# Fused pre-norm sparse and dilated attention layer with output projection and residual

A Trainium2 kernel in raw Bass, and a series of changes to it. Each change is traced through the code, then its result is given.

The kernel streams weight chunks from HBM through the slots of `raw`; the activation engine rounds each pair into a high part, the vector engine subtracts to get the low part, and the tensor engine accumulates the products in PSUM. Between those pairs the same engines, with GpSimd adding the squares, run the pre-norm statistics, the rotary angles, the attention units and the gated mixing. The output projection then runs over eight column chunks of 512, with squares summed per chunk for the post norm. A closing section computes the inverse root for each of the two token tiles, scales the rows, adds the residual and stores the result in pieces. Every engine has its own instruction stream, and named semaphores with counted waits order them.

## The inputs

The reference program's inputs, by name, type and shape:

~~~text
x: float32 [1, 256, 4096]
positions: int32 [1, 256]
pre_norm_w: float32 [1, 4096]
post_norm_w: float32 [1, 4096]
w_in: float32 [1, 4096, 15408]
b_gate: float32 [1, 48]
cmp_pe_k: float32 [1, 32, 128]
cmp_pe_v: float32 [1, 32, 128]
cmp_wk1: float32 [1, 4096, 256]
cmp_wk2: float32 [1, 256, 128]
cmp_wv1: float32 [1, 4096, 256]
cmp_wv2: float32 [1, 256, 128]
w_out: float32 [1, 4096, 4096]
~~~

## The kernel

This version passes the check below. Parts that the changes do not touch are left out, as marked.

~~~python
import math
from contextlib import ExitStack
import concourse.bass as bass
import numpy as np
from concourse import mybir
from concourse.alu_op_type import AluOpType as ALU
F32 = mybir.dt.float32
F32R = mybir.dt.float32r
I32 = mybir.dt.int32
ACT = mybir.ActivationFunctionType
AX = mybir.AxisListType
P = 128
D_MODEL, SEQ, HEAD = 4096, 256, 128
TILES = SEQ // P
KB = D_MODEL // P
PAIRS = KB // 2
NC = 512
GROUPS = 4
HPG = 4
N_HEADS = 16
N_GATE = 3 * N_HEADS
CMP_LEN, CMP_STRIDE, CMP_HIDDEN = 32, 16, 256
N_CMP = SEQ // CMP_STRIDE - 1
CMP_PAD = 16
ROW_STEP = 32
SCALE = HEAD ** -0.5
EPS = 1e-6
NEG = -1e30
ROPE_THETA = 10000.0
RAW_SLOTS, SPLIT_SLOTS, LEAD = 4, 4, 3
HELD = 6
WARM_UP = 6
_SIZES = [2048, 2048, N_GATE] + [512] * 6 + [2048] * 4
QA, ZA, GA, KC, VC, KSL, VSL, KW, VW, QB, KBC, VB, ZB = [sum(_SIZES[:i]) for i in range(13)]
C_KSL, C_VSL = 0, 1
C_KC, C_VC, C_VW = 2, 3, 4
C_KW, C_CMP, C_QA0 = 5, 6, 7
STARTERS = 2
C_A = 8
C_B = C_A + 2 * GROUPS - 1
C_OUT = C_B + 4 * GROUPS
N_OUT = D_MODEL // NC
FILL_KSL, FILL_HIDDEN, FILL_GATE, FILL_KW, FILL_KC, FILL_VC, FILL_A = 4, 6, 7, (8, 10), 9, 11, 12
FILLS_A, FILLS_FINAL = 11, 2
FILL_B = FILL_A + GROUPS * (FILLS_A + FILLS_FINAL) - FILLS_FINAL
FILLS_B = FILLS_FINAL + 2 + 2 + 3
FILL_LAST = FILL_B + GROUPS * FILLS_B
UNITS_A, UNITS_B = 7, 3
UNIT_B = GROUPS * UNITS_A
UNITS = [(0, 0, 4), (1, 0, 2), (1, 2, 2)]
SQUARE_STEPS = [3, 4, 5] + [STARTERS * n for n in range(3, PAIRS)]
XT_PIECES = [(0, 1), (1, 2), (2, 4)] + [(k, k + 4) for k in range(4, KB, 4)]
VECTOR_PIECES = [[(0, 1024), (1024, 2048), (2048, 3072), (3072, 3584), (3584, 4096)],
                 [(1536, 1792), (1792, 2304), (2304, 2816), (2816, 3584), (3584, 4096)]]
TENSOR_PIECES = [(0, 512), (512, 1024), (1024, 1536)]
TRANSFERS = sum(len(v) for v in VECTOR_PIECES) + len(TENSOR_PIECES)
MASK_COLS = 128 + 384 + 384
CONST_COLS = MASK_COLS + 2 * CMP_PAD + TILES + 64 + 2 * CMP_LEN + N_GATE + 1
def beside(n, j):
    return 2 * n + j
def build(nc, x, x_t, positions, norm_cols, consts, w_in, w1, w2, post_w, w_out, out):
    ctx = ExitStack()
    with ctx:
        at = [1152]
        def sb(name, shape, dt=F32, offset=None):
            size = 4 * math.prod(shape[1:])
            where = at[0] if offset is None else offset
            if offset is None:
                at[0] += (size + 31) // 32 * 32
            t = nc.alloc_sbuf_tensor_at(name, shape, dt, offset=where)
            return t, where
        x_parts, _ = sb("x_parts", [P, KB, 2, SEQ], F32R)
        x_hi, x_lo = x_parts[:, :, 0, :], x_parts[:, :, 1, :]
        mix_t, region = sb("mix_t", [P, KB, SEQ])
        xt_raw, _ = sb("xt_raw", [P, KB, SEQ], offset=region)
        flat, _ = sb("flat", [P, CMP_LEN, 2, 2, GROUPS * CMP_PAD], F32R, offset=region)
        y, _ = sb("y", [P, TILES, D_MODEL], offset=region)
        raw, _ = sb("raw", [P, RAW_SLOTS, 2, NC])
        w_parts, _ = sb("w_parts", [P, 2, SPLIT_SLOTS, 2, NC], F32R)
        w_hi, w_lo = w_parts[:, 0, :, :, :], w_parts[:, 1, :, :, :]
        k_t, late = sb("k_t", [P, 2, HPG, SEQ])
        v_tok, _ = sb("v_tok", [P, 2, TILES, NC])
        qraw_t, q_off = sb("qraw_t", [P, HPG, SEQ])
        qrot_t, _ = sb("qrot_t", [P, HPG, SEQ])
        probs, p_off = sb("probs", [P, 4, NC])
        x_tok, _ = sb("x_tok", [P, TILES, D_MODEL], offset=late)
        blocks, _ = sb("blocks", [P, 2, HPG, N_CMP, CMP_STRIDE], offset=p_off)
        gate_raw, _ = sb("gate_raw", [P, KB, N_GATE], offset=q_off)
        probs_t, pt_off = sb("probs_t", [P, 2, NC])
        mixed, _ = sb("mixed", [P, TILES, NC])
        held_14, _ = sb("held_14", [P, 2, 2, NC], F32R, offset=pt_off)
        wpost, _ = sb("wpost", [P, 2, NC])
        gate_w, _ = sb("gate_w", [P, KB, 2 * N_GATE], F32R, offset=pt_off)
        tok_a, tok_off = sb("tok_a", [P, TILES, NC])
        tok_b, _ = sb("tok_b", [P, TILES, NC])
        held_15, _ = sb("held_15", [P, 2, 2, NC], F32R, offset=tok_off)
        held = {PAIRS - 2: held_14, PAIRS - 1: held_15}
        rot, _ = sb("rot", [P, TILES, NC])
        rot_tmp, _ = sb("rot_tmp", [P, NC])
        cst, _ = sb("cst", [P, CONST_COLS])
        pos_i, _ = sb("pos_i", [P, TILES], I32)
        pos_f, _ = sb("pos_f", [P, TILES])
        trig, _ = sb("trig", [P, 2, TILES, 64])
        turns, vc_off = sb("turns", [P, 2, TILES, 64])
        w2_sb, _ = sb("w2_sb", [P, 2, 2, P])
        halves, _ = sb("halves", [P, 2, CMP_HIDDEN])
        fold, _ = sb("fold", [P, 64])
        hidden, _ = sb("hidden", [P, CMP_HIDDEN])
        gelu, _ = sb("gelu", [P, CMP_HIDDEN])
        gelu_rows, _ = sb("gelu_rows", [P, 2, GROUPS, HPG * ROW_STEP], offset=p_off)
        vc, _ = sb("vc", [P, GROUPS, HPG, HEAD], offset=vc_off)
        at[0] = vc_off + 4 * GROUPS * HPG * HEAD
        kc_t, _ = sb("kc_t", [P, GROUPS * CMP_PAD])
        gates, _ = sb("gates", [P, TILES, N_HEADS, 3])
        rows_c, _ = sb("rows_c", [P, TILES, HPG, ROW_STEP])
        probs_c = rows_c[:, :, :, 0:CMP_PAD]
        negmax, _ = sb("negmax", [P, 4, HPG])
# ... lines 118 to 120 left out
        cstat, _ = sb("cstat", [P, 4, TILES, HPG])
        stat, _ = sb("stat", [P, 8, TILES])
        scl, _ = sb("scl", [P, 2, TILES])
        ssq, _ = sb("ssq", [P, 2, TILES])
        ssum, _ = sb("ssum", [P, TILES])
        junk, _ = sb("junk", [P, NC])
        gate_sum = junk[0:2 * N_GATE, 0:SEQ]
        assert at[0] <= nc.sbuf_usable_end, at[0]
        norm_w, _ = sb("norm_w", [P, KB])
        assert at[0] <= nc.sbuf_usable_end, at[0]
        col = 0
        square_sum = rot[:, 0, :].rearrange("p (k t) -> p k t", k=2)
        squares = [tok_a[:, i, :].rearrange("p (k t) -> p k t", k=2) for i in range(2)]
        def const(width):
            nonlocal col
            col += width
            return cst[:, col - width:col]
# ... lines 138 to 145 left out
        def psum(name, shape):
            return ctx.enter_context(nc.psum_tensor(name, shape, F32))
# ... lines 148 to 153 left out
        def sem(name):
            return ctx.enter_context(nc.semaphore(name))
        raw_landed = [sem(f"raw_landed{i}") for i in range(RAW_SLOTS)]
        norm_landed = sem("norm_landed")
        first_landed = [sem(f"first_landed{i}") for i in range(STARTERS)]
        first_hi = sem("first_hi")
        first_lo = sem("first_lo")
# ... lines 161 to 180 left out
        scores_done = sem("scores_done")
        scores_free = sem("scores_free")
        max_ready = sem("max_ready")
        exp_done = sem("exp_done")
        recip_done = sem("recip_done")
        weight_done = sem("weight_done")
        probs_ready = sem("probs_ready")
        heads_done = sem("heads_done")
        rope_muls = sem("rope_muls")
        rope_subs = sem("rope_subs")
        rope_done = sem("rope_done")
        ez_ready = sem("ez_ready")
        silu_step = sem("silu_step")
        mix_ready = sem("mix_ready")
        chain = sem("chain")
        angles_ready = sem("angles_ready")
        trig_ready = sem("trig_ready")
        squares_done = sem("squares_done")
        squares_added = sem("squares_added")
        sumsq_done = sem("sumsq_done")
        gatew_step = sem("gatew_step")
        gate_done = sem("gate_done")
        gate_moved = sem("gate_moved")
        var_ready = sem("var_ready")
        rms_ready = sem("rms_ready")
        stats_ready = sem("stats_ready")
        root_done = sem("root_done")
        bias_ready = sem("bias_ready")
        flat_zeroed = sem("flat_zeroed")
        flat_step = sem("flat_step")
        gate_exp = sem("gate_exp")
        rows_zeroed = sem("rows_zeroed")
        rows_ready = sem("rows_ready")
        vc_zeroed = sem("vc_zeroed")
        cmp_step = sem("cmp_step")
        halves_ready = sem("halves_ready")
        gelu_step = sem("gelu_step")
        gelu_ready = sem("gelu_ready")
        tanh_done = sem("tanh_done")
        y_square = sem("y_square")
        y_scaled = sem("y_scaled")
        ssum_done = sem("ssum_done")
        y_added = sem("y_added")
        diag_ready = sem("diag_ready")
        y_summed = sem("y_summed")
        y_moved = sem("y_moved")
        final_ready = sem("final_ready")
        last_tile0 = sem("last_tile0")
        out_done = sem("out_done")
        block = ctx.enter_context(nc.Block())
        w_in_v = w_in.rearrange("(k p) c -> p k c", p=P)
        w1_v = w1.rearrange("(k p) c -> p k c", p=P)
        w_out_v = w_out.rearrange("(k p) c -> p k c", p=P)
        x_v = x.rearrange("(t p) d -> p t d", p=P)
        xt_v = x_t.rearrange("(k p) t -> p k t", p=P)
        out_v = out.rearrange("(t p) d -> p t d", p=P)
        def lag(v):
            return not isinstance(v, int) or v > 0
        def starter(n, j):
            return STARTERS * n + j
        @block.sync
        def _(sp):
            def load_pair(src, c, n, col, width=NC):
                first = sp.snap(col) if not isinstance(col, int) else col
                if lag(16 * c + n - RAW_SLOTS + 1):
                    sp.wait_ge(lo_ready, 16 * c + (n - RAW_SLOTS + 1))
                sp.dma_start(raw[:, n % RAW_SLOTS, :, 0:width],
                             src[:, 2 * n:2 * n + 2, bass.ds(first, width)]
                             ).then_inc(raw_landed[n % RAW_SLOTS], 16)
            def load_chunk(src, c, col, width=NC, start=0):
                for n in range(start, PAIRS):
                    load_pair(src, c, n, col, width)
# ... lines 253 to 302 left out
            def load_residual(col):
                first = sp.snap(col) if not isinstance(col, int) else col
                for t in range(TILES):
                    sp.dma_start(x_tok[:, t, bass.ds(first, NC)], x_v[:, t, bass.ds(first, NC)]
                                 ).then_inc(xres_landed, 16)
            def load_post(j, c, col):
                first = sp.snap(col)
                sp.wait_ge(acc0_free, c - 1)
                sp.wait_ge(acc1_free, c - 1)
                sp.dma_start(wpost[:, j, :], post_w[0:1, bass.ds(first, NC)].broadcast_to([P, NC])
                             ).then_inc(wpost_landed[j], 16)
# ... lines 314 to 329 left out
        def _(pool):
            for n in range(1, PAIRS):
                pool.wait_ge(squares_done, n + 1)
                if n > 1:
                    pool.wait_ge(squares_added, n - 1)
                nc.gpsimd.tensor_tensor(square_sum, square_sum, squares[n % 2], ALU.add).then_inc(squares_added, 1)
            pool.wait_ge(sumsq_done, 1)
            pool.wait_ge(x_ready, PAIRS)
# ... lines 338 to 378 left out
        def _(pe):
# ... lines 380 to 413 left out
            def transpose4(src, fill):
                if fill is not None:
                    pe.wait_ge(tr_free, fill)
                for b in range(4):
                    last = nc.tensor.transpose(trans[:, b * P:(b + 1) * P], src[:, b * P:(b + 1) * P], ident)
                last.then_inc(tr_done, 1)
            def rotated(t, tile_no, fill):
                pe.wait_ge(rope_done, tile_no + 1)
                transpose4(rot[:, t, :], fill)
            def unit_scores(u, unit, q_t, keys, fills):
                t, h0, nh = UNITS[u]
                pe.wait_ge(tr_free, fills)
                pe.wait_ge(scores_free, unit)
                nk = P * (t + 1)
                for i in range(nh):
                    last = nc.tensor.matmul(scores[:, i * nk:(i + 1) * nk], q_t[:, h0 + i, t * P:(t + 1) * P],
                                            keys(h0 + i, nk), start=True, stop=True)
                last.then_inc(scores_done, 1)
            def unit_transpose(slot, unit, fill):
                pe.wait_ge(probs_ready, unit + 1)
                transpose4(probs[:, slot, :], fill)
            def unit_values(u, slot, values, fill, first, last_one):
                t, h0, nh = UNITS[u]
                pe.wait_ge(tr_free, fill + 1)
                for i in range(nh):
                    for b in range(t + 1):
                        blk = i * (t + 1) + b
                        last = nc.tensor.matmul(heads[:, t, (h0 + i) * P:(h0 + i + 1) * P],
                                                probs_t[:, slot % 2, blk * P:(blk + 1) * P], values(h0 + i, b),
                                                start=(first and blk == 0), stop=(last_one and b == t),
                                                skip_group_check=True)
                return last
# ... lines 446 to 500 left out
            def final(n, fill, tiles_mixed):
                if n in (6, 10):
                    t = (n - 6) // 4
                    pe.wait_ge(mix_ready, tiles_mixed + t + 1)
                    transpose4(mixed[:, t, :], fill + t)
# ... lines 506 to 594 left out
            def attention_a_chunk(c, g, fill, unit, tiles_rotated):
                for n in range(PAIRS):
                    attention_a(n, c, g, fill, unit, tiles_rotated)
                    gemm_pair(c, n, 1)
# ... lines 599 to 627 left out
            for t in range(TILES):
                for n in range(PAIRS - HELD, PAIRS):
                    gemm_pair(C_OUT + N_OUT - 1, n, 1, tiles=(t,), late=held.get(n))
            pe.wait_ge(xres_landed, 16 * TILES * N_OUT)
            for (c, end), bank in zip(TENSOR_PIECES, sum_banks):
                nc.tensor.matmul(bank, ident, x_tok[:, 1, c:end], start=True, stop=False)
# ... lines 634 to 638 left out
        def _(act):
# ... lines 640 to 644 left out
            def split(c, n, width=NC):
                act.wait_ge(raw_landed[n % RAW_SLOTS], 16 * (PAIRS // RAW_SLOTS * c + n // RAW_SLOTS + 1))
                if lag(16 * c + n - SPLIT_SLOTS + 1):
                    act.wait_ge(weights_used, 16 * c + (n - SPLIT_SLOTS + 1))
                nc.scalar.activation(w_hi[:, n % SPLIT_SLOTS, :, 0:width], raw[:, n % RAW_SLOTS, :, 0:width],
                                     ACT.Copy).then_inc(hi_ready, 1)
            def evacuate(c, parity, dst, scale):
                act.wait_ge(weights_used, PAIRS * (c + 1))
                nc.scalar.activation(dst, acc[:, parity, 0, :], ACT.Copy, scale=scale).then_inc(acc0_free, 1)
            def take_fill(fill, dst, src=None, scale=1.0):
                act.wait_ge(tr_done, fill + 1)
                src = trans[:, :].rearrange("p (h t) -> p h t", h=HPG) if src is None else src
                nc.scalar.activation(dst, src, ACT.Copy, scale=scale).then_inc(tr_free, 1)
            def exp_unit(u, slot, unit):
                t, h0, nh = UNITS[u]
                nk = P * (t + 1)
                act.wait_ge(max_ready, unit + 1)
                for i in range(nh):
                    p = probs[:, slot, i * nk:(i + 1) * nk]
                    last = nc.scalar.activation(p, p, ACT.Exp, bias=negmax[:, slot, i:i + 1],
                                                accum_out=den[:, slot, i:i + 1])
                last.then_inc(exp_done, 1)
            def exp_z(t, c, tile_no):
                act.wait_ge(acc0_free if t == 0 else acc1_free, c)
                nc.scalar.activation(mixed[:, t, :], tok_b[:, t, :], ACT.Exp, scale=-1.0).then_inc(ez_ready, 1)
            r0, rq0 = scl[:, 0, 0:1], scl[:, 1, 0:1]
            def square_pair(n):
                if n == 0:
                    out = square_sum
                else:
                    out = squares[n % 2]
                    if n > 2:
                        act.wait_ge(squares_added, n - 2)
                nc.scalar.activation(out, xt_raw[:, 2 * n:2 * n + 2, :], ACT.Square).then_inc(squares_done, 1)
            def first_split(p, kk):
                act.wait_ge(first_landed[p] if kk == 0 else raw_landed[p], 16)
                nc.scalar.activation(w_hi[:, p, kk, :], raw[:, p, kk, :], ACT.Copy
                                     ).then_inc(first_hi if kk == 0 else hi_ready, 1)
            def x_block(n):
                for k in (2 * n, 2 * n + 1):
                    if n == 0:
                        first_split(0, k)
                    if k == 0:
                        act.wait_ge(norm_landed, 16)
                    act.wait_ge(xt_landed[[i for i, (a, b) in enumerate(XT_PIECES) if a <= k < b][0]], 16)
                    nc.scalar.activation(x_hi[:, k, :], xt_raw[:, k, :], ACT.Copy, scale=norm_w[:, k:k + 1]
                                         ).then_inc(xhi_ready, 1)
            for p in range(STARTERS * PAIRS + LEAD):
                n = p // STARTERS
                if p == STARTERS * PAIRS + LEAD - 1:
                    act.wait_ge(stats_ready, 1)
                    act.wait_ge(weights_used, STARTERS * PAIRS - 1)
                    nc.scalar.activation(tok_b[:, 0, :], acc[:, 1, 0, :], ACT.Copy, scale=r0).then_inc(acc0_free, 1)
                if n < PAIRS and p % STARTERS == 0:
                    x_block(n)
# ... lines 700 to 706 left out
                if p == STARTERS * PAIRS:
                    act.wait_ge(angles_ready, 1)
                    nc.scalar.activation(trig[:, :, :, :], trig[:, :, :, :], ACT.Sin).then_inc(trig_ready, 1)
                    act.wait_ge(var_ready, 1)
                    nc.scalar.activation(stat[:, 2, :], stat[:, 1, :], ACT.Sqrt).then_inc(root_done, 1)
            evacuate(C_VSL, 0, v_tok[:, 0, 0, :], r0)
            for n in range(LEAD, PAIRS + LEAD):
# ... lines 714 to 724 left out
            for p in range(LEAD, 2 * PAIRS + LEAD):
# ... lines 726 to 728 left out
                if p == 2 * PAIRS + LEAD - 1:
                    act.wait_ge(weights_used, 16 * C_KW + beside(PAIRS - 1, 0) + 1)
                    nc.scalar.activation(tok_a[:, 0, :], acc[:, 0, 0, :], ACT.Copy, scale=r0).then_inc(acc0_free, 1)
                split(C_KW, p)
            for n in range(LEAD, PAIRS + LEAD):
# ... lines 734 to 775 left out
            def mixing_frame(c, tiles_mixed):
                evacuate(c - 1, 1, tok_b[:, 0, :], r0)
                for n in range(LEAD, PAIRS + LEAD):
                    split(c, n)
                    if n - LEAD in (0, 1):
                        exp_z(n - LEAD, c, tiles_mixed + n - LEAD)
                evacuate(c, 0, tok_a[:, 0, :], rq0)
# ... lines 783 to 787 left out
            with act.Fori(0, GROUPS) as g:
                mixing_frame(C_B + 4 * g, 2 * (GROUPS - 1) + 2 * g)
                for j in range(2):
                    for n in range(LEAD, PAIRS + LEAD):
# ... lines 792 to 795 left out
                        split(C_B + 1 + j + 4 * g, n)
                    evacuate(C_B + 1 + j + 4 * g, (j + 1) % 2, tok_a[:, 0, :] if j == 0 else v_tok[:, 0, 0, :], r0)
                for n in range(LEAD, PAIRS + LEAD):
                    at = n - LEAD
# ... lines 800 to 806 left out
            def square(n, parity):
                act.wait_ge(weights_used, PAIRS * (C_OUT + n + 1))
                act.wait_ge(acc1_free, C_OUT + n)
                nc.scalar.activation(junk[:, :], acc[:, parity, 0, :], ACT.Square, accum_out=ssq[:, parity, 0:1]
                                     ).then_inc(y_square, 1)
                act.wait_ge(y_scaled, n + 1)
                act.wait_ge(y_square, n + 1)
                nc.scalar.activation(junk[:, :], acc[:, parity, 1, :], ACT.Square, accum_out=ssq[:, parity, 1:2]
                                     ).then_inc(acc1_free, 1)
            def mix_block(n):
                act.wait_ge(weights_used, PAIRS * (C_OUT - 1) + n + 1)
                act.wait_ge(tr_free, FILL_LAST + (2 if n >= PAIRS - 2 else 0))
                nc.scalar.activation(x_hi[:, 2 * n:2 * n + 2, :], mix_t[:, 2 * n:2 * n + 2, :], ACT.Copy
                                     ).then_inc(mixhi_ready, 1)
# ... lines 821 to 823 left out
            for n in range(LEAD, PAIRS + LEAD):
                if n < PAIRS:
                    mix_block(n)
                split(C_OUT, n)
                if n - LEAD in (0, 1):
                    exp_z(n - LEAD, C_OUT, 4 * GROUPS - 2 + n - LEAD)
            square(0, 0)
            with act.Fori(0, (N_OUT - 2) // 2) as i:
                for j in range(2):
                    for n in range(LEAD, PAIRS + LEAD):
                        split(C_OUT + 1 + j + 2 * i, n)
                    square(1 + j + 2 * i, (j + 1) % 2)
            nc.scalar.activation(stat[:, 5, :], stat[:, 1, :], ACT.Sqrt)
            for n in range(LEAD, PAIRS - 2):
                split(C_OUT + N_OUT - 1, n)
            for n in (PAIRS - 2, PAIRS - 1):
                act.wait_ge(raw_landed[n % RAW_SLOTS], 16 * (PAIRS // RAW_SLOTS * (C_OUT + N_OUT - 1) + n // RAW_SLOTS + 1))
                nc.scalar.activation(held[n][:, 0, :, :], raw[:, n % RAW_SLOTS, :, :], ACT.Copy).then_inc(hi_ready, 1)
            act.wait_ge(acc1_free, C_OUT + N_OUT - 1)
            for t in range(TILES):
                if t == 0:
                    act.wait_ge(last_tile0, 1)
                else:
                    act.wait_ge(weights_used, PAIRS * (C_OUT + N_OUT))
                    act.wait_ge(y_square, N_OUT)
                nc.scalar.activation(junk[:, :], acc[:, 1, t, :], ACT.Square, accum_out=ssq[:, 1, t:t + 1]
                                     ).then_inc(y_square, 1)
                act.wait_ge(y_square, N_OUT + t)
                act.wait_ge(bias_ready, 1)
                nc.scalar.activation(stat[:, 2, t:t + 1], ssq[:, 1, t:t + 1], ACT.Sqrt, bias=stat[:, 0, t:t + 1],
                                     scale=1.0 / D_MODEL).then_inc(root_done, 1)
                act.wait_ge(final_ready, 1 + t)
            nc.scalar.activation(diag, ident, ACT.Copy, scale=scl[:, 0, 1:2]).then_inc(diag_ready, 1)
            for j, ((c, end), bank) in enumerate(zip(TENSOR_PIECES, sum_banks)):
                act.wait_ge(y_summed, j + 1)
                nc.scalar.activation(y[:, 1, c:end], bank, ACT.Copy).then_inc(y_moved, 1)
                act.wait_ge(y_moved, j + 1)
                act.dma_start(out_v[:, 1, c:end], y[:, 1, c:end]).then_inc(out_done, 16)
        @block.vector
        def _(dve):
            V = nc.vector
            links = [0]
            def link(ins):
                links[0] += 1
                ins.then_inc(chain, 1)
                dve.wait_ge(chain, links[0])
            def split(c, n, width=NC):
                dve.wait_ge(hi_ready, 16 * c + n + 1)
                s = n % SPLIT_SLOTS
                V.tensor_tensor(w_lo[:, s, :, 0:width], raw[:, n % RAW_SLOTS, :, 0:width],
                                w_hi[:, s, :, 0:width].bitcast(F32), ALU.subtract).then_inc(lo_ready, 1)
            def evacuate(c, parity, dst, scale, t=1):
                dve.wait_ge(weights_used, PAIRS * (c + 1))
                V.tensor_scalar(dst, acc[:, parity, t, :], scale, None, ALU.mult
                                ).then_inc(acc0_free if t == 0 else acc1_free, 1)
            def take_fill(fill, dst):
                dve.wait_ge(tr_done, fill + 1)
                V.tensor_scalar(dst, trans[:, :].rearrange("p (h t) -> p h t", h=HPG), 1.0, None, ALU.mult
                                ).then_inc(tr_free, 1)
            def variance(sums, t=slice(0, TILES)):
                V.tensor_scalar(stat[:, 1, t], sums, 1.0 / D_MODEL, EPS, ALU.mult, ALU.add
                                ).then_inc(var_ready, 1)
            def inverse_rms(which, then, count=1, t=slice(0, TILES)):
                dve.wait_ge(root_done, which)
                link(V.reciprocal(stat[:, 3, t], stat[:, 2, t]))
                link(V.tensor_tensor(stat[:, 4, t], stat[:, 3, t], stat[:, 3, t], ALU.mult))
                link(V.scalar_tensor_tensor(stat[:, 4, t], stat[:, 4, t], -0.5, stat[:, 1, t], ALU.mult, ALU.mult))
                V.scalar_tensor_tensor(scl[:, 0, t], stat[:, 4, t], 1.5, stat[:, 3, t], ALU.add, ALU.mult
                                       ).then_inc(then, 1)
                dve.wait_ge(then, count)
            r = [scl[:, 0, t:t + 1] for t in range(TILES)]
            rq1 = scl[:, 1, 1:2]
            def first_rest(p, kk):
                dve.wait_ge(first_hi if kk == 0 else hi_ready, p + 1)
                V.tensor_tensor(w_lo[:, p, kk, :], raw[:, p, kk, :], w_hi[:, p, kk, :].bitcast(F32), ALU.subtract
                                ).then_inc(first_lo if kk == 0 else lo_ready, 1)
            def x_rest(n):
                for k in (2 * n, 2 * n + 1):
                    if n == 0:
                        first_rest(0, k)
                    if k == 0:
                        dve.wait_ge(norm_landed, 16)
                    dve.wait_ge(xhi_ready, k + 1)
                    last = V.scalar_tensor_tensor(x_lo[:, k, :], xt_raw[:, k, :], norm_w[:, k:k + 1],
                                                  x_hi[:, k, :].bitcast(F32), ALU.mult, ALU.subtract)
                    if k == 0:
                        last.then_inc(first_x_lo, 1)
                last.then_inc(x_ready, 1)
# ... lines 912 to 916 left out
            def angles(step):
                if step == 0:
                    link(V.tensor_copy(pos_f[:, :], pos_i[:, :]))
                if step in (1, 2):
                    for t in range(TILES):
                        link(V.tensor_scalar(trig[:, step - 1, t, :], inv_freq, pos_f[:, t:t + 1], None, ALU.mult))
                if step == 3:
                    link(V.tensor_scalar(turns[:, 0, :, :], trig[:, 0, :, :], 1 / (2 * math.pi), None, ALU.mult))
# ... lines 925 to 936 left out
            V.memset(hidden[:, :], 0.0).then_inc(zeros_ready, 1)
            V.memset(stat[:, 5, :], 0.0).then_inc(zeros_ready, 1)
            for p in range(STARTERS * PAIRS + LEAD):
                n = p // STARTERS
                if p == STARTERS * PAIRS + LEAD - 1:
                    dve.wait_ge(weights_used, STARTERS * PAIRS - 1)
                    V.tensor_scalar(tok_b[:, 1, :], acc[:, 1, 1, :], r[1], None, ALU.mult).then_inc(acc1_free, 1)
                if n < PAIRS and p % STARTERS == 0:
# ... lines 945 to 954 left out
                if p == STARTERS * PAIRS:
                    dve.wait_ge(sumsq_done, 1)
                    variance(trans[:, 0:TILES])
                    inverse_rms(1, rms_ready)
                    V.tensor_scalar(scl[:, 1, :], scl[:, 0, :], SCALE, None, ALU.mult).then_inc(stats_ready, 1)
                    dve.wait_ge(stats_ready, 1)
            evacuate(C_VSL, 0, v_tok[:, 0, 1, :], r[1])
            dve.wait_ge(flat_zeroed, 2)
            def flat_rows(i, at):
                if at in (1, 2):
                    take_fill(2 * i + at - 1, k_t[:, i, :, (at - 1) * P:at * P])
                if at in (4, 5):
# ... lines 967 to 969 left out
                    pe_row = pe_t[:, i, a, :].unsqueeze(1).unsqueeze(1).broadcast_to([P, HPG, N_CMP, CMP_STRIDE])
                    V.tensor_tensor(blocks[:, a, :, :, :], src, pe_row, ALU.add).then_inc(flat_step, 1)
                if at in (6, 7, 8, 9):
                    a = at % 2
# ... lines 974 to 989 left out
            for n in range(LEAD, PAIRS + LEAD):
                split(C_VW, n)
                flat_rows(1, n - LEAD)
                if n - LEAD == 11:
                    dve.wait_ge(gatew_step, 1)
                    V.tensor_tensor(gate_w[:, :, N_GATE:2 * N_GATE], gate_raw[:, :, :],
                                    gate_w[:, :, 0:N_GATE].bitcast(F32), ALU.subtract).then_inc(gatew_step, 1)
                    V.tensor_tensor(fold[:, :], ident[:, 0:64], ident[:, 64:P], ALU.add).then_inc(halves_ready, 1)
            evacuate(C_VW, 1, v_tok[:, 1, 1, :], r[1])
            for p in range(LEAD, 2 * PAIRS + LEAD):
# ... lines 1000 to 1004 left out
            for v in range(2):
                V.tensor_reduce(halves[:, v, :], acc[:, 1, v, :].rearrange("p (two c) -> p c two", two=2), AX.X, ALU.add
                                ).then_inc(acc0_free if v == 0 else acc1_free, 1)
            V.tensor_copy(gate_sum, scores[0:2 * N_GATE, 0:SEQ]).then_inc(gate_moved, 1)
            for n in range(LEAD, PAIRS + LEAD):
                at = n - LEAD
# ... lines 1011 to 1018 left out
                if at == 3:
# ... lines 1020 to 1027 left out
                    dve.wait_ge(gelu_step, 1)
                    V.tensor_scalar(gelu[:, :], gelu[:, :], 0.044715, 1.0, ALU.mult, ALU.add).then_inc(gelu_step, 1)
                    dve.wait_ge(gelu_step, 2)
                    V.tensor_tensor(gelu[:, :], gelu[:, :], hidden[:, :], ALU.mult).then_inc(gelu_step, 1)
# ... lines 1032 to 1049 left out
            evacuate(C_QA0, 0, tok_a[:, 1, :], rq1)
            def mask_unit(u, slot, unit, bias):
                t, h0, nh = UNITS[u]
                nk = P * (t + 1)
                b = (bias[:, 0:P] if t == 0 else bias[:, P:3 * P]).unsqueeze(1).broadcast_to([P, nh, nk])
                p = probs[:, slot, :].rearrange("p (h n) -> p h n", h=nh)
                dve.wait_ge(scores_done, unit + 1)
                V.tensor_tensor(p, scores[:, :].rearrange("p (h n) -> p h n", h=nh), b, ALU.add
                                ).then_inc(scores_free, 1)
                dve.wait_ge(scores_free, unit + 1)
                V.tensor_reduce(negmax[:, slot, 0:nh], p, AX.X, ALU.max, negate=True).then_inc(max_ready, 1)
            def normalise_unit(u, slot, unit, recips, weights=None, gate=None):
# ... lines 1062 to 1065 left out
                dve.wait_ge(exp_done, unit + 1)
                V.reciprocal(f, den[:, slot, 0:nh]).then_inc(recip_done, 1)
                dve.wait_ge(recip_done, recips + 1)
                if gate is not None:
# ... lines 1070 to 1073 left out
            def attention_a_frame(c, g, unit):
                for n in range(LEAD, PAIRS + LEAD):
# ... lines 1076 to 1095 left out
                    if at == 4:
                        dve.wait_ge(exp_done, unit + 1)
                        V.tensor_reduce(cstat[:, 1, :, :], probs_c[:, :, :, :], AX.X, ALU.add).then_inc(cmp_step, 1)
                        dve.wait_ge(cmp_step, 4 * g + 2)
                        V.reciprocal(cstat[:, 2, :, :], cstat[:, 1, :, :]).then_inc(cmp_step, 1)
                        dve.wait_ge(cmp_step, 4 * g + 3)
                        V.tensor_tensor(cstat[:, 3, :, :], cstat[:, 2, :, :], gates[:, :, bass.ds(HPG * g, HPG), 0],
# ... lines 1103 to 1112 left out
            def mix_tile(at, group):
# ... lines 1114 to 1118 left out
                if step == 0:
                    dve.wait_ge(ez_ready, 2 * group + t + 1)
                    V.tensor_scalar(m, m, 1.0, None, ALU.add).then_inc(silu_step, 1)
                    dve.wait_ge(silu_step, base + 1)
                if step < 2:
                    half = m[:, step * 256:(step + 1) * 256]
                    V.reciprocal(half, half).then_inc(silu_step, 1)
                else:
                    dve.wait_ge(silu_step, base + 3)
# ... lines 1128 to 1131 left out
            def store_mixed(at, group, fill):
                if at in (6, 10):
                    t = (at - 6) // 4
                    take_fill(fill + t, mix_t[:, bass.ds(HPG * group, HPG), t * P:(t + 1) * P])
            def mixing_frame(c, group, fill):
                evacuate(c - 1, 1, tok_b[:, 1, :], r[1])
                for n in range(LEAD, PAIRS + LEAD):
                    store_mixed(n - LEAD, group, fill)
                    split(c, n)
                    mix_tile(n - LEAD, group)
                evacuate(c, 0, tok_a[:, 1, :], rq1)
# ... lines 1143 to 1146 left out
            with dve.Fori(0, GROUPS) as g:
                mixing_frame(C_B + 4 * g, GROUPS - 1 + g, FILL_B + FILLS_B * g)
                for j in range(2):
                    for n in range(LEAD, PAIRS + LEAD):
                        split(C_B + 1 + j + 4 * g, n)
                    evacuate(C_B + 1 + j + 4 * g, (j + 1) % 2, tok_a[:, 1, :] if j == 0 else v_tok[:, 0, 1, :], r[1])
                for n in range(LEAD, PAIRS + LEAD):
                    at = n - LEAD
# ... lines 1155 to 1161 left out
            def scale_chunk(n, parity, cols, uses):
                dve.wait_ge(weights_used, PAIRS * (C_OUT + n + 1))
                dve.wait_ge(wpost_landed[parity], 16 * uses)
                V.tensor_tensor(y[:, 1, cols], acc[:, parity, 1, :], wpost[:, parity, :], ALU.mult).then_inc(y_scaled, 1)
                dve.wait_ge(y_square, n + 1)
                V.tensor_tensor(y[:, 0, cols], acc[:, parity, 0, :], wpost[:, parity, :], ALU.mult).then_inc(acc0_free, 1)
                dve.wait_ge(acc1_free, C_OUT + n + 1)
            def mix_rest(n):
                dve.wait_ge(mixhi_ready, n + 1)
                V.tensor_tensor(x_lo[:, 2 * n:2 * n + 2, :], mix_t[:, 2 * n:2 * n + 2, :],
                                x_hi[:, 2 * n:2 * n + 2, :].bitcast(F32), ALU.subtract).then_inc(mix_ready_pairs, 1)
            for n in range(LEAD):
                mix_rest(n)
            evacuate(C_OUT - 1, 1, tok_b[:, 1, :], r[1])
            for n in range(LEAD, PAIRS + LEAD):
                store_mixed(n - LEAD, 2 * GROUPS - 1, FILL_LAST)
                if n < PAIRS:
                    mix_rest(n)
                split(C_OUT, n)
                mix_tile(n - LEAD, 2 * GROUPS - 1)
            scale_chunk(0, 0, slice(0, NC), 1)
            V.tensor_copy(ssum[:, :], ssq[:, 0, :]).then_inc(ssum_done, 1)
            with dve.Fori(0, (N_OUT - 2) // 2) as i:
                for j in range(2):
                    for n in range(LEAD, PAIRS + LEAD):
                        split(C_OUT + 1 + j + 2 * i, n)
                    scale_chunk(1 + j + 2 * i, (j + 1) % 2, bass.ds(NC * (1 + j) + 2 * NC * i, NC),
                                1 + j + i)
                    dve.wait_ge(ssum_done, 1 + j + 2 * i)
                    V.tensor_tensor(ssum[:, :], ssum[:, :], ssq[:, (j + 1) % 2, :], ALU.add).then_inc(ssum_done, 1)
            for n in range(LEAD, PAIRS - 2):
                split(C_OUT + N_OUT - 1, n)
            for n in (PAIRS - 2, PAIRS - 1):
                dve.wait_ge(hi_ready, 16 * (C_OUT + N_OUT - 1) + n + 1)
                V.tensor_tensor(held[n][:, 1, :, :], raw[:, n % RAW_SLOTS, :, :], held[n][:, 0, :, :].bitcast(F32),
                                ALU.subtract).then_inc(lo_ready, 1)
            last_cols = slice(NC * (N_OUT - 1), NC * N_OUT)
            dve.wait_ge(wpost_landed[1], 16 * (N_OUT // 2))
            dve.wait_ge(xres_landed, 16 * TILES * N_OUT)
            dve.wait_ge(ssum_done, N_OUT - 1)
            V.tensor_scalar(stat[:, 0, :], ssum[:, :], 1.0 / D_MODEL, EPS, ALU.mult, ALU.add).then_inc(bias_ready, 1)
            dve.wait_ge(bias_ready, 1)
            def last_stats(t):
                one = slice(t, t + 1)
                dve.wait_ge(y_square, N_OUT + t)
                link(V.scalar_tensor_tensor(stat[:, 1, one], ssq[:, 1, one], 1.0 / D_MODEL, stat[:, 0, one],
                                            ALU.mult, ALU.add))
                link(V.tensor_scalar(stat[:, 1, one], stat[:, 1, one], -0.5, None, ALU.mult))
                dve.wait_ge(root_done, 2 + t)
                link(V.reciprocal(stat[:, 3, one], stat[:, 2, one]))
                link(V.scalar_tensor_tensor(stat[:, 4, one], stat[:, 3, one], stat[:, 1, one], stat[:, 3, one],
                                            ALU.mult, ALU.mult))
                V.scalar_tensor_tensor(scl[:, 0, one], stat[:, 4, one], 1.5, stat[:, 3, one], ALU.add, ALU.mult
                                       ).then_inc(final_ready, 1)
                dve.wait_ge(final_ready, 1 + t)
            def add_residual(t, pieces):
                for c, end in pieces:
                    if end == D_MODEL:
                        V.tensor_tensor(y[:, t, last_cols], acc[:, 1, t, :], wpost[:, 1, :], ALU.mult
                                        ).then_inc(y_scaled, 1)
                        dve.wait_ge(y_scaled, N_OUT + t)
                    V.scalar_tensor_tensor(y[:, t, c:end], y[:, t, c:end], r[t], x_tok[:, t, c:end],
                                           ALU.mult, ALU.add).then_inc(y_added, 1)
            for t in range(TILES):
                last_stats(t)
                add_residual(t, VECTOR_PIECES[t])
def constants():
    i, j = np.arange(SEQ)[:, None], np.arange(SEQ)[None, :]
    dist = i - j
    causal = np.where(dist >= 0, 0.0, NEG)
    seen = sum(((dist >= 0) & (dist % d == 0) & (dist // d <= w // d)).astype(int)
               for w, d in ((128, 1), (512, 4), (2048, 16)))
    dilated = np.where(seen > 0, np.log(np.maximum(seen, 1)), NEG)
    c = np.arange(CMP_PAD)[None, :]
    valid = (c * CMP_STRIDE + CMP_LEN - 1 <= i) & (c < N_CMP)
    cmp_bias = np.where(valid, 0.0, NEG)
    tok = lambda a: a.reshape(TILES, P, -1).transpose(1, 0, 2).reshape(P, -1)
    two = lambda a: np.concatenate([a[:P, :P], a[P:, :]], axis=1)
    half = HEAD // 2
    inv = np.float32(ROPE_THETA) ** (-np.arange(half, dtype=np.float32) / np.float32(half))
    return [np.eye(P), two(causal), two(dilated), tok(cmp_bias), tok(valid.any(axis=1, keepdims=True)),
            np.broadcast_to(inv, (P, half))]
def kernel(x, positions, pre_norm_w, post_norm_w, w_in, b_gate, cmp_pe_k, cmp_pe_v,
# ... lines 1245 to 1252 left out
    arrays = {
        "in_x": x,
        "in_x_t": np.ascontiguousarray(x.T),
        "in_positions": np.ascontiguousarray(np.asarray(positions, dtype=np.int32)[0].reshape(TILES, P).T),
        "in_norm": np.ascontiguousarray(f(pre_norm_w)[0].reshape(KB, P).T),
        "in_table": np.ascontiguousarray(table),
        "in_w_in": np.ascontiguousarray(f(w_in)[0]),
# ... lines 1260 to 1265 left out
    t = {n: nc.dram_tensor(n, a.shape, mybir.dt.from_np(a.dtype), kind="ExternalInput").ap()
         for n, a in arrays.items()}
    out = nc.dram_tensor("out_0", (SEQ, D_MODEL), F32, kind="ExternalOutput").ap()
    build(nc, t["in_x"], t["in_x_t"], t["in_positions"], t["in_norm"], t["in_table"], t["in_w_in"], t["in_w1"], t["in_w2"],
          t["in_post_w"], t["in_w_out"], out)
    r = run_bass_kernel_spmd(nc, [arrays], core_ids=[0])
    return r.results[0]["out_0"].reshape(1, SEQ, D_MODEL)
~~~

## The check

Each version is built for the chip and then run in the instruction-level simulator with its race detector on. The run must end, and the outputs must be finite and agree with the reference within bounds. A version can fail by a data race (a PSUM bank conflict among them), a semaphore race, a deadlock, NaN or inf, wrong values, a read of memory that it has not written, or a refusal by the build. The simulator fills memory that was never written with NaN and refuses most reads of bytes that still belong to an earlier tile.

## Change 1, to the kernel above

~~~diff
--- before.py
+++ after.py
@@ -51,7 +51,7 @@
 SQUARE_STEPS = [3, 4, 5] + [STARTERS * n for n in range(3, PAIRS)]
 XT_PIECES = [(0, 1), (1, 2), (2, 4)] + [(k, k + 4) for k in range(4, KB, 4)]
 VECTOR_PIECES = [[(0, 1024), (1024, 2048), (2048, 3072), (3072, 3584), (3584, 4096)],
-                 [(1536, 1792), (1792, 2304), (2304, 2816), (2816, 3584), (3584, 4096)]]
+                 [(1536, 2048), (2048, 3072), (3072, 4096)]]
 TENSOR_PIECES = [(0, 512), (512, 1024), (1024, 1536)]
 TRANSFERS = sum(len(v) for v in VECTOR_PIECES) + len(TENSOR_PIECES)
 MASK_COLS = 128 + 384 + 384
@@ -848,10 +848,8 @@
                     act.wait_ge(y_square, N_OUT)
                 nc.scalar.activation(junk[:, :], acc[:, 1, t, :], ACT.Square, accum_out=ssq[:, 1, t:t + 1]
                                      ).then_inc(y_square, 1)
-                act.wait_ge(y_square, N_OUT + t)
-                act.wait_ge(bias_ready, 1)
-                nc.scalar.activation(stat[:, 2, t:t + 1], ssq[:, 1, t:t + 1], ACT.Sqrt, bias=stat[:, 0, t:t + 1],
-                                     scale=1.0 / D_MODEL).then_inc(root_done, 1)
+                act.wait_ge(var_ready, 2 + t)
+                nc.scalar.activation(stat[:, 2, t:t + 1], stat[:, 1, t:t + 1], ACT.Sqrt).then_inc(root_done, 1)
                 act.wait_ge(final_ready, 1 + t)
             nc.scalar.activation(diag, ident, ACT.Copy, scale=scl[:, 0, 1:2]).then_inc(diag_ready, 1)
             for j, ((c, end), bank) in enumerate(zip(TENSOR_PIECES, sum_banks)):
@@ -1199,21 +1197,12 @@
             dve.wait_ge(wpost_landed[1], 16 * (N_OUT // 2))
             dve.wait_ge(xres_landed, 16 * TILES * N_OUT)
             dve.wait_ge(ssum_done, N_OUT - 1)
-            V.tensor_scalar(stat[:, 0, :], ssum[:, :], 1.0 / D_MODEL, EPS, ALU.mult, ALU.add).then_inc(bias_ready, 1)
-            dve.wait_ge(bias_ready, 1)
             def last_stats(t):
                 one = slice(t, t + 1)
                 dve.wait_ge(y_square, N_OUT + t)
-                link(V.scalar_tensor_tensor(stat[:, 1, one], ssq[:, 1, one], 1.0 / D_MODEL, stat[:, 0, one],
-                                            ALU.mult, ALU.add))
-                link(V.tensor_scalar(stat[:, 1, one], stat[:, 1, one], -0.5, None, ALU.mult))
-                dve.wait_ge(root_done, 2 + t)
-                link(V.reciprocal(stat[:, 3, one], stat[:, 2, one]))
-                link(V.scalar_tensor_tensor(stat[:, 4, one], stat[:, 3, one], stat[:, 1, one], stat[:, 3, one],
-                                            ALU.mult, ALU.mult))
-                V.scalar_tensor_tensor(scl[:, 0, one], stat[:, 4, one], 1.5, stat[:, 3, one], ALU.add, ALU.mult
-                                       ).then_inc(final_ready, 1)
-                dve.wait_ge(final_ready, 1 + t)
+                link(V.tensor_tensor(stat[:, 0, one], ssum[:, one], ssq[:, 1, one], ALU.add))
+                variance(stat[:, 0, one], one)
+                inverse_rms(2 + t, final_ready, 1 + t, one)
             def add_residual(t, pieces):
                 for c, end in pieces:
                     if end == D_MODEL:
~~~

The change computes the closing variance on the vector engine through `variance` and `inverse_rms`, takes a plain `Sqrt` of it, and cuts the second tile's residual into three pieces. Two things are to be checked: whether `var_ready` reaches `2 + t` only once `stat[:, 1, t:t + 1]` is written, and whether each wider piece reads columns of `y` that are already scaled.

`variance` attaches its `var_ready` increment to the write of `stat[:, 1, t]`. The early call `variance(trans[:, 0:TILES])` makes the count 1, and `last_stats(0)` and `last_stats(1)` make it 2 and 3. `act.wait_ge(var_ready, 2 + t)` asks for 2, then 3. Ahead of each of these last two calls the vector engine waits for `y_square` at `N_OUT + t` and, through `link`, for the sum in `stat[:, 0, one]`. `inverse_rms` then waits for `root_done` at `2 + t`, which the `Sqrt` raises after reading that variance. Count and write agree for both tiles.

`N_OUT` is 8. Seven `scale_chunk` calls fill columns 0 to 3583 of `y[:, 1, ...]` and bring `y_scaled` to 7; the last piece of tile 0 makes it 8 and waits for 8, so all seven writes are complete before tile 1 starts. Pieces (1536, 2048) and (2048, 3072) lie inside those columns. For (3072, 4096), `end == D_MODEL` holds, so `last_cols` is written and `y_scaled` is awaited at 9 before the addition. The pieces cover 512 + 1024 + 1024 = 2560 columns, exactly those after `TENSOR_PIECES`.

Verdict: it passes the check.

Result: the version passed the check.

## Change 2, on top of change 1

~~~diff
--- before.py
+++ after.py
@@ -51,7 +51,7 @@
 SQUARE_STEPS = [3, 4, 5] + [STARTERS * n for n in range(3, PAIRS)]
 XT_PIECES = [(0, 1), (1, 2), (2, 4)] + [(k, k + 4) for k in range(4, KB, 4)]
 VECTOR_PIECES = [[(0, 1024), (1024, 2048), (2048, 3072), (3072, 3584), (3584, 4096)],
-                 [(1536, 2048), (2048, 3072), (3072, 4096)]]
+                 [(1536, 1792), (1792, 2304), (2304, 2816), (2816, 3584), (3584, 4096)]]
 TENSOR_PIECES = [(0, 512), (512, 1024), (1024, 1536)]
 TRANSFERS = sum(len(v) for v in VECTOR_PIECES) + len(TENSOR_PIECES)
 MASK_COLS = 128 + 384 + 384
@@ -848,8 +848,10 @@
                     act.wait_ge(y_square, N_OUT)
                 nc.scalar.activation(junk[:, :], acc[:, 1, t, :], ACT.Square, accum_out=ssq[:, 1, t:t + 1]
                                      ).then_inc(y_square, 1)
-                act.wait_ge(var_ready, 2 + t)
-                nc.scalar.activation(stat[:, 2, t:t + 1], stat[:, 1, t:t + 1], ACT.Sqrt).then_inc(root_done, 1)
+                act.wait_ge(y_square, N_OUT + t)
+                act.wait_ge(bias_ready, 1)
+                nc.scalar.activation(stat[:, 2, t:t + 1], ssq[:, 1, t:t + 1], ACT.Sqrt, bias=stat[:, 0, t:t + 1],
+                                     scale=1.0 / D_MODEL).then_inc(root_done, 1)
                 act.wait_ge(final_ready, 1 + t)
             nc.scalar.activation(diag, ident, ACT.Copy, scale=scl[:, 0, 1:2]).then_inc(diag_ready, 1)
             for j, ((c, end), bank) in enumerate(zip(TENSOR_PIECES, sum_banks)):
@@ -1197,6 +1199,8 @@
             dve.wait_ge(wpost_landed[1], 16 * (N_OUT // 2))
             dve.wait_ge(xres_landed, 16 * TILES * N_OUT)
             dve.wait_ge(ssum_done, N_OUT - 1)
+            V.tensor_scalar(stat[:, 0, :], ssum[:, :], 1.0 / D_MODEL, EPS, ALU.mult, ALU.add).then_inc(bias_ready, 1)
+            dve.wait_ge(bias_ready, 1)
             def last_stats(t):
                 one = slice(t, t + 1)
                 dve.wait_ge(y_square, N_OUT + t)
~~~

The change restores the five residual pieces, the biased `Sqrt` and the write that signals `bias_ready`, and leaves `last_stats` on `variance` and `inverse_rms`. Two things are to be checked: whether `inverse_rms` reads `stat[:, 1, one]` only after the write in `variance` has completed, and whether `stat[:, 0, t:t + 1]` holds the intended bias throughout the `Sqrt` that reads it.

In `last_stats(t)`, `variance` writes `stat[:, 1, one]`, and `inverse_rms` reads it in its first `scalar_tensor_tensor`. Between the two stand `V.reciprocal` and a `tensor_tensor`, both passed to `link`, which waits on `chain`. Both stand after that write in the vector engine's queue, and each is awaited before the read. This place holds.

`stat[:, 0, :]` is first written as `ssum` / 4096 plus `EPS`, which raises `bias_ready` to 1. `last_stats(0)` then waits for `y_square` at 8 and overwrites `stat[:, 0, one]` with the raw sum of `ssum` and `ssq`. On the activation engine the `Sqrt` waits for `y_square` at 8 and `bias_ready` at 1, then reads `stat[:, 0, t:t + 1]` as its bias. The same eighth increment releases both engines, and `bias_ready` has been 1 since before the overwrite. The vector engine waits on `root_done` only inside `inverse_rms`, after overwriting. Nothing orders write against read, and a late read takes an unscaled sum as bias: a data race.

Verdict: it fails with a data race.

Result: the version failed with a data race.

~~~text
RaceCondition: Single-core race (core 0)
READ(stat_94) without proper synchronization with prior op WRITE(stat_94) which is DVE instruction #1081, but this READ is only synchronized with DVE instructions through #1080.
Prior Instruction I-14514 : DVE TensorTensor wait:S[y_square]>=8 out=[dt.float32@stat_94_set:[[16, 128], [1, 1]]] in=[dt.float32@ssum_97_set:[[2, 128], [1, 1]], dt.float32@ssq_96_set+2:[[4, 128], [1, 1]]] op=AluOpType.add  update:S[chain]++1
Current Instruction I-12822 : ACT Activation wait:S[bias_ready]>=1 out=[dt.float32@stat_94_set+4:[[16, 128], [1, 1]]] in=[dt.float32@ssq_96_set+2:[[4, 128], [1, 1]], dt.float32@stat_94_set:[[16, 128], [1, 1]], 0.000244140625, 0] func=ActivationFunctionType.Sqrt  update:S[root_done]++1
~~~

## Change 3, on top of change 1

~~~diff
--- before.py
+++ after.py
@@ -51,7 +51,7 @@
 SQUARE_STEPS = [3, 4, 5] + [STARTERS * n for n in range(3, PAIRS)]
 XT_PIECES = [(0, 1), (1, 2), (2, 4)] + [(k, k + 4) for k in range(4, KB, 4)]
 VECTOR_PIECES = [[(0, 1024), (1024, 2048), (2048, 3072), (3072, 3584), (3584, 4096)],
-                 [(1536, 2048), (2048, 3072), (3072, 4096)]]
+                 [(1536, 1792), (1792, 2304), (2304, 2816), (2816, 3584), (3584, 4096)]]
 TENSOR_PIECES = [(0, 512), (512, 1024), (1024, 1536)]
 TRANSFERS = sum(len(v) for v in VECTOR_PIECES) + len(TENSOR_PIECES)
 MASK_COLS = 128 + 384 + 384
@@ -205,7 +205,6 @@
         rms_ready = sem("rms_ready")
         stats_ready = sem("stats_ready")
         root_done = sem("root_done")
-        bias_ready = sem("bias_ready")
         flat_zeroed = sem("flat_zeroed")
         flat_step = sem("flat_step")
         gate_exp = sem("gate_exp")
~~~

The change returns the second tile's residual to five pieces and removes the declaration of `bias_ready`. Two things are to be checked: whether the counts on `y_added` and `TRANSFERS` follow the new length of `VECTOR_PIECES[1]`, and whether no remaining wait or increment names `bias_ready`.

`add_residual` runs `for c, end in pieces` and adds 1 to `y_added` per piece, so the two tiles give 5 + 5 = 10. `TRANSFERS` is `sum(len(v) for v in VECTOR_PIECES) + len(TENSOR_PIECES)`, which is 5 + 5 + 3 = 13. Both numbers come from the table itself, and the table now equals that of the kernel above, which passed. The new pieces of tile 1 hold 256 + 512 + 512 + 768 + 512 = 2560 columns, from 1536 to 4096 without a gap. The first four end at 3584, inside the columns of the seven `scale_chunk` calls, which the wait for `y_scaled` at 8 in tile 0 covers. The fifth equals `last_cols`, which is written and awaited at 9 first.

In the version it starts from, the closing `Sqrt` follows `act.wait_ge(var_ready, 2 + t)`, and `variance` inside `last_stats` raises that count to 2 and 3. The write that carried `.then_inc(bias_ready, 1)` and both waits on that name are absent there. The deleted declaration therefore has no user, and each other semaphore is a separate object that `sem` returns, reached by its own Python name.

Verdict: it passes the check.

Result: the version passed the check.
